# A change to a kernel

A Trainium2 kernel in raw Bass. Each change is traced through the code before it is run; then its result is given, and at the end why.

## The inputs

From the reference program:

~~~python
D_MODEL = 1024
BATCH = 1
SEQ = 256
DEPTH = 2
CHUNK = 64
N_META = 16
Q_BLOCK = 128
EPS = 1e-5
N_A_LAYERS = DEPTH // 2
N_B_LAYERS = DEPTH - N_A_LAYERS
DIFF_HEAD_DIM = 64
DIFF_HEADS = D_MODEL // (2 * DIFF_HEAD_DIM)
DIFF_V_DIM = 2 * DIFF_HEAD_DIM
ROPE_THETA = 500000.0
ROT_DIM = DIFF_HEAD_DIM // 4
MLA_HEADS = D_MODEL // 64
MLA_NOPE = 64
MLA_ROPE = 32
MLA_V = 64
Q_LORA = 3 * D_MODEL // 8
KV_LORA = D_MODEL // 4
MLA_ROPE_THETA = 10000.0
D_FF = 128 * ((8 * D_MODEL // 3 + 127) // 128)
CONV_W = 3
HEAD_DIM = 64
N_HEADS_A = D_MODEL // (2 * HEAD_DIM)
N_HEADS_B = D_MODEL // (2 * HEAD_DIM)
N_KV_B = N_HEADS_B // 4
N_HEADS_C = D_MODEL // HEAD_DIM
WINDOW_B = 128
DILATION_PAIRS = ((128, 1), (512, 4), (2048, 16))
BLOCK = 128
D_FF_2 = 4 * D_MODEL
EPS_2 = 1e-6
EVEN_IN_WIDTH = 3 * N_HEADS_A * HEAD_DIM + N_HEADS_B * HEAD_DIM + 2 * N_KV_B * HEAD_DIM
EVEN_MIX_WIDTH = (N_HEADS_A + N_HEADS_B) * HEAD_DIM
ODD_MIX_WIDTH = N_HEADS_C * HEAD_DIM
def setup_inputs(seed=0):
    out = dict(first_inputs(seed))
    for name, value in second_inputs(seed + 1).items():
        if name != "x":
            out[name + "_2"] = value
    return out
def setup_inputs(seed=0):
    import zlib
    import numpy as np
    out = dict(_drawn_inputs(seed))
    spreads = {}
    factors = {'a_sub_norm': 2.834,
     'kv_norm': 8.0,
     'kv_a_norm': 8.0,
     'b_attn_norm': 8.0,
     'b_q_a_norm': 8.0,
     'ffn_norm': 2.823,
     'ffn_conv_b': 8.0,
     'g_mix_2': 4.286,
     'a_q_gain_2': 8.0,
     'a_k_gain_2': 8.0,
     'b_q_gain_2': 8.0,
     'b_k_gain_2': 8.0,
     'c_q_gain_2': 8.0,
     'c_k_gain_2': 8.0,
     'b_sinks_2': 24.304}
    for name, (base, spread) in spreads.items():
        noise = np.random.default_rng([zlib.crc32(name.encode()), seed]).standard_normal(out[name].shape)
        drawn = base * np.exp(spread * noise) if base else spread * noise
        out[name] = __import__('jax').numpy.asarray(drawn.astype(out[name].dtype))
    for name, factor in factors.items():
        out[name] = (out[name] * factor).astype(out[name].dtype)
    return out
~~~

## The kernel

This version passes the check below. Parts that the changes do not touch are left out, as marked.

~~~python
from contextlib import ExitStack
import numpy as np
import concourse.bass as bass
from concourse import mybir
F32 = mybir.dt.float32
F32R = mybir.dt.float32r
ALU = mybir.AluOpType
ACT = mybir.ActivationFunctionType
AX = mybir.AxisListType
ds = bass.ds
P = 128
D = 1024
META = 16
SEQ = 256
T = META + SEQ
KC = D // P
# ... lines 17 to 20 left out
SPL = 2
# ... lines 22 to 42 left out
LINEARS = (
# ... lines 44 to 58 left out
    ("up0",      16, 1, 32,  8, 128,  256, META, SEQ, "relu2", "G"),
# ... lines 60 to 62 left out
    ("up1",      16, 1, 32,  8, 128,  256, META, SEQ, "relu2", "G"),
    ("down1",    16, 2,  8, 16, 128,  128, META, SEQ, "res",   "D"),
)
AFTER = {"a_o": ("ffn0",), "out0": ("b_attn", "kv"), "b_o": ("ffn1",), "out1": ("mix0",), "e_o": ("mlp0",),
         "down0": ("mix1",), "f_o": ("mlp1",)}
SCALED_BY = {"a_qk": "a_attn", "a_v": "a_attn", "in0": "ffn0", "dq": "b_attn", "dkv": "b_attn", "dkr": "b_attn",
             "uq": "q_a", "in1": "ffn1", "e_in": "mix0", "up0": "mlp0", "o_in": "mix1", "up1": "mlp1"}
SUM_AT = {"a_qk": ("a_attn", 1, 3), "in0": ("ffn0", 0, 5), "dq": ("b_attn", 0, 5), "in1": ("ffn1", 0, 5),
          "up0": ("mlp0", 1, 7), "up1": ("mlp1", 1, 7)}
# ... lines 72 to 86 left out
def stages():
    made, sizes, turn, freed = {}, [], 0, {"A": 0, "D": 0, "G": HEAD}
    before = None
    for name, n, spg, blocks, kcs, mw, row, first, tokens, kind, by in LINEARS:
        st = Part()
        st.name, st.slots, st.spg, st.blocks, st.kcs, st.mw = name, n, spg, blocks, kcs, mw
        st.first, st.n, st.kind, st.by = first, tokens, kind, by
        st.slot0, st.turn, st.before = len(sizes), turn, before
        st.per = row // mw
        st.width = [min(st.per, blocks - j * st.per) * mw if spg == 1 else mw for j in range(n)]
        if kind == "mix":
# ... lines 98 to 102 left out
            assert len(st.seq) == blocks and len(st.width) == n
        sizes += [kcs * w for w in st.width]
        st.step = 2 if spg == 2 else 1
        st.turns = blocks * st.step
        turn += st.turns
        st.freed = {}
        for e in by:
            st.freed[e] = freed[e]
            freed[e] += st.turns // len(by) if kind == "gated" else st.turns
            if kind == "mix":
                freed[e] += len(st.d_blocks) - st.turns if e == "D" else -len(st.d_blocks)
        st.freed_end = {e: freed[e] for e in by}
        st.per_body = 4 if spg == 2 else 4 * st.per
        st.banks = 8 if kind == "gated" else 4
        st.early, st.lin = LIN_BANKS.get(name, ((), tuple(range(st.banks))))
        st.loops = (n - 2) // 4 if (n - 2) // 4 >= 2 and kind not in ("mix", "out") else 0
# ... lines 119 to 124 left out
def ge(eng, sem, i, a, c):
    if isinstance(i, int):
        if i * a + c > 0:
            eng.wait_ge(sem, i * a + c)
    else:
        assert c > 0, c
        eng.wait_ge(sem, i * a + c)
def program(nc, tokens, weights, vecs, consts, even_bias, forget_w, out):
    ST, SIZES = stages()
    NSLOTS = len(SIZES)
    with ExitStack() as ctx:
        def sem(name):
            return ctx.enter_context(nc.semaphore(name))
# ... lines 138 to 156 left out
        rstd = sb("rstd", T)
# ... lines 158 to 196 left out
        def v_(name, k=0, parts=slice(0, P)):
            return vec[parts, VEC[name] + k:VEC[name] + k + 1]
# ... lines 199 to 233 left out
        rstd_made = sem("rstd_made")
# ... lines 235 to 242 left out
        lo_made = sem("lo_made")
# ... lines 244 to 251 left out
        x_rest = sem("x_rest")
# ... lines 253 to 264 left out
        ratioed = sem("ratioed")
        o_sq = sem("o_sq")
        cosed = sem("cosed")
        squared = sem("squared")
        ssq = sem("ssq")
# ... lines 270 to 275 stand in the diff
        def freed_by(st, turn):
            if st.kind == "gated":
                e, n = ("D", turn // 2 + 1) if turn % 2 == 0 else ("G", turn // 2 + 1)
                return [(freed[e], st.freed[e] + n)]
            if st.kind == "mix":
                kind = st.seq[turn][1]
                e, n = "D" if kind == "qk" else "A", sum(q[1] == kind for q in st.seq[:turn + 1])
# ... lines 283 to 297 left out
        def norm(gain, e, dim, src, chunks, first, n, dst=None):
            p = Part()
            p.gain, p.eps, p.dim, p.src, p.chunks = gain, e, dim, src, chunks
            p.first, p.n, p.dst, p.over = first, n, dst, rstd
            p.ssq, p.squared = take(ssq, chunks), take(squared, chunks - 1)
            p.summed, p.lned, p.rstd = take(summed, 1), take(lned, 1), take(rstd_made, 1)
            if src != "h":
                p.scaled = take(scaled, chunks)
                p.rounded, p.rest = take(x_rounded, chunks), take(x_rest, chunks)
            return p
        def raw_x(x, gain, first, n, among=1, nth=0, of=None):
            p = Part()
            p.x, p.gain, p.first, p.n, p.among, p.nth = x, gain, first, n, among, nth
            if of is None:
                p.rounded, p.rest = take(x_rounded, KC * among), take(x_rest, KC * among)
            else:
                p.rounded, p.rest = of.rounded, of.rest
# ... lines 315 to 317 left out
        def split_x(chunks, x="x"):
            p = Part()
            p.x = x
            p.rounded, p.rest = take(x_rounded, chunks), take(x_rest, chunks)
            p.turned = take(o_turned, chunks) if x == "x" else None
            return p
        def hcol(c, first, n):
            return h[:, c * T + first:c * T + first + n]
# ... lines 326 to 353 left out
        def pairs(o, name, stage, vwidth):
            a = Part()
            a.o, a.name, a.st, a.vwidth = o, name, ST[stage], vwidth
            a.last = len(a.st.seq) - 1
# ... lines 358 to 367 left out
        N, X = {}, {}
        N["a_attn"] = norm("a_attn", 0, D, "h", KC, 0, T)
        X["a_attn"] = raw_x("x", "a_attn", 0, T)
        for name in ("a_qk", "dkr", "uq"):
            st = ST[name]
            st.rope = take(roped, st.blocks)
            assert take(shuffled, st.blocks) == take(sined, st.blocks) == take(cosed, st.blocks) == st.rope
# ... lines 375 to 377 left out
        X["ffn0"] = raw_x("x2", "ffn0", 0, T)
# ... lines 379 to 383 left out
        for name in ("out0", "out1"):
            ST[name].unscaled = take(unscaled, ST[name].blocks)
        N["b_attn"] = norm("b_attn", 0, D, "h", KC, 0, T)
        X["b_attn"] = raw_x("x", "b_attn", 0, T, 2, 0)
        X["kv"] = raw_x("x2", "kv", 0, T, 2, 1, X["b_attn"])
# ... lines 389 to 394 left out
        N["ffn1"] = norm("ffn1", 0, D, "h", KC, 14, T - 14)
        X["ffn1"] = raw_x("x2", "ffn1", 14, T - 14)
        N["final"] = norm("final", 0, D, "h", KC, META, SEQ)
        N["mix0"] = Part()
# ... lines 399 to 405 stand in the diff
        X["mlp0"] = raw_x("x", "mlp0", META, SEQ)
        N["mix1"] = norm("mix1", 1, D, "h", KC, META, SEQ)
        X["mix1"] = raw_x("x", "mix1", META, SEQ)
        atO = pairs(oO, "O", "o_in", D)
        xO = split_x(KC, "x2")
        N["mlp1"] = norm("mlp1", 1, D, "h", KC, META, SEQ)
        X["mlp1"] = raw_x("x", "mlp1", META, SEQ)
        for name in ("down0", "down1"):
            ST[name].unscaled = take(unscaled, ST[name].blocks)
        GAIN = {"mix0": both}
        for name in ("in0", "in1", "up0", "up1"):
# ... lines 417 to 428 left out
        def unit_evicted(a, s):
            at = {0: (), 1: (0, 1)}.get(s, (s,))
            return [a.st.units.index(b) for b in at if b in a.st.units]
# ... lines 432 to 469 left out
        def from_x(p):
            return (lambda k, n: (x_tile(p, 0)[:, k * T:k * T + n], x_tile(p, 1)[:, k * T:k * T + n])), x_rest, \
                lambda k: p.rest + k + 1
        def from_raw(name):
            p = X[name]
            return (lambda k, n: (x_tile(p, 0)[:, k * T:k * T + n], x_tile(p, 1)[:, k * T:k * T + n])), x_rest, \
                lambda k: p.rest + raw_at(p, k)
# ... lines 477 to 479 left out
        src = {
# ... lines 481 to 486 left out
            "ukv": from_cols(oB2["c_hi"], oB2["c_lo"], T, x_rest, N["kv_a"].rest),
            "uq": from_cols(oB2["c_hi"], oB2["c_lo"], T, x_rest, N["q_a"].rest, 2),
            "b_o": from_x(xB),
            "e_in": from_raw("mix0"), "e_o": from_x(xE),
            "up0": from_raw("mlp0"), "up1": from_raw("mlp1"),
            "down0": from_cols(oG["g_hi"], oG["g_lo"], SEQ, g_rest, ST["up0"].g_rest),
            "down1": from_cols(oG["g_hi"], oG["g_lo"], SEQ, g_rest, ST["up1"].g_rest),
# ... lines 494 to 507 left out
        def norm_src(n, c):
            if n.src == "h":
                return hcol(c, n.first, n.n)
# ... lines 511 to 540 left out
        def ends(st, i, j):
            return isinstance(i, int) and j == st.slots - 1
# ... lines 543 to 546 left out
        def over(name):
            return N[SCALED_BY[name]].over
# ... lines 549 to 560 left out
        def _(sp):
            sp.dma_start(vec[:, :], vecs).then_inc(vecs_in, 16)
            def load(st, i, j):
                s = st.slot0 + j
                n = SIZES[s]
                ge(sp, lo_made, i, 8, 2 * (s - RAW + 1))
                at = (s % RAW) * SLOT
                row = weights[i * 4 + s:i * 4 + s + 1, :, 0:n] if isinstance(i, int) else \
                    weights[ds(i * 4 + s, 1), :, 0:n]
                row = row.rearrange("a p n -> (a p) n")
                if isinstance(i, int) and s == 0:
# ... lines 572 to 575 left out
                if isinstance(i, int) and s == 1:
# ... lines 577 to 584 left out
            last = ST["down1"]
            for k in range(KC):
                sp.wait_ge(freedD, last.freed["D"] + 2 * (k + 1))
                sp.dma_start(out[k], hcol(k, META, SEQ)).then_inc(stored, 16)
            sp.wait_ge(stored, 16 * KC)
        @block.tensor
        def _(pe):
# ... lines 592 to 596 left out
                pe.matmul(target, hi, xs[1], start=False, stop=False)
                return pe.matmul(target, lo, xs[0], start=False, stop=stop)
            def slot(st, i, j, first):
                operand, x_sem, x_at = src[st.name]
# ... lines 601 to 608 stand in the diff
                order = [(c, b) for c in range(st.kcs) for b in range(blocks)]
                if blocks > 2:
                    order = [(c, b) for b in range(blocks) for c in range(st.kcs)]
                waited = set()
                for c, b in order:
# ... lines 614 to 619 stand in the diff
                            for freeing, at in bank_before(st, bank_of(st, turn)):
                                pe.wait_ge(freeing, at)
                            if st.kind == "gated" and turn == 4:
                                pe.wait_ge(lned, N[SCALED_BY[st.name]].lned + 1)
                        elif st.kind == "gated":
                            if b == 0:
                                ge(pe, freedD, i, 4, st.freed["D"] + j - 3)
                            else:
                                ge(pe, gated, i, 4, st.freed["G"] + j - 3)
                        else:
                            for e in st.by:
                                ge(pe, freed[e], i, 4 * (1 if st.spg == 2 else st.per), st.freed[e] + turn - 3)
                    kc = jj * st.kcs + c
# ... lines 633 to 636 left out
                    if st.kind == "gated" and b == 1 and st.layer == 1:
# ... lines 638 to 642 left out
                    mm = passes(target, s, slice(w0, w0 + st.mw), xs, kc == 0, kc == st.spg * st.kcs - 1)
                    if c == st.kcs - 1:
                        mm.then_inc(done, 1)
                    if first and (j, c) == SUM_AT.get(st.name, ("", -1, 0))[1:] and b == blocks - 1:
                        norm_sum(N[SUM_AT[st.name][0]])
            def linear(st):
                if st.loops:
                    for j in range(4):
                        slot(st, 0, j, True)
                    with pe.Fori(1, st.loops) as i:
                        for j in range(4):
                            slot(st, i, j, False)
                    done_slots = 4 * st.loops
                else:
                    done_slots = 0
                for j in range(done_slots, st.slots):
                    slot(st, 0, j, done_slots == 0)
            def mixed_part(st, s, c):
                operand, x_sem, x_at = src[st.name]
                j, kind, m, b = st.seq[s]
                at, width, n = st.slot0 + j, st.width[j], KC * st.width[j]
                w0 = (b * KC + c) * P if kind == "qk" else c * width
                w1 = w0 + (P if kind == "qk" else width)
                half = 0 if w1 <= n // 2 else 1
                if c == 0 or half and w0 * 2 == n:
                    pe.wait_ge(lo_made, 2 * at + half + 1)
# ... lines 669 to 675 left out
                if kind == "qk":
# ... lines 677 to 685 left out
            def mixed_stage(st, a, x, out_st, n):
# ... lines 687 to 692 left out
                for s in range(2, a.last + 1):
# ... lines 694 to 709 left out
                for b in range(4):
                    for c in range(4):
                        out_part(out_st, a, b, c)
                    if b % 2:
                        pair_steps(a, a.last + 1 + b // 2)
                for b in range(4):
                    out_part(out_st, a, b, 4)
                for b in range(4):
                    out_part(out_st, a, b, 5)
                    if b == 1:
                        pair_steps(a, a.last + 3)
# ... lines 721 to 727 left out
            def out_part(st, a, k, c):
# ... lines 729 to 731 left out
                if c % 4 == 0:
                    pe.wait_ge(lo_made, 2 * s + (1 if k % 4 < 2 else 2))
                if c == 0:
# ... lines 735 to 737 left out
                    elif k < 4:
# ... lines 739 to 753 left out
            def turn_rstd(a):
                over_t = over(a.st.name)
                pe.wait_ge(rstd_made, N[SCALED_BY[a.st.name]].rstd + 1)
# ... lines 757 to 778 left out
            def pair_scores(a, n):
# ... lines 780 to 782 left out
                elif a.name == "O":
# ... lines 784 to 806 left out
            def pair_mix(a, n):
# ... lines 808 to 813 left out
                if n:
                    pe.wait_ge(x_rest, (xE if a.name == "E" else xO).rest + n)
# ... lines 816 to 819 left out
                                       a.o["PT"][:, at:at + cols], start=k == 0, stop=k == 1)
                mm.then_inc(mixed, 1)
            def norm_sum(n):
                pe.wait_ge(ssq, n.ssq + n.chunks)
                if n.lned:
# ... lines 825 to 831 stand in the diff
                for c in range(KC):
                    x = src["o_in"][0](c, SEQ)
                    hi, lo = oO["fg_hi"][:, c * 16:c * 16 + 16], oO["fg_lo"][:, c * 16:c * 16 + 16]
                    to = bank(7, 0, SEQ, slice(0, 16))
                    pe.matmul(to, hi, x[0], start=c == 0, stop=False)
# ... lines 837 to 851 left out
            def turn_v(a, unit):
# ... lines 853 to 861 left out
                for lo, n, col in widths:
                    for parts, view, shift, w in vT_of(a, unit, lo, n):
                        tr = pe.transpose(bank(7, col + shift, w, slice(0, n)), view,
# ... lines 865 to 935 left out
            def turn_o(a, x, b):
                first, banks = o_banks(a)
                to = first + b % banks
                if b >= banks:
                    pe.wait_ge(x_rest, x.rest + b + 1 - banks)
                elif a.maps == 2:
# ... lines 942 to 998 left out
            mixed_stage(ST["e_in"], atE, xE, ST["e_o"], N["final"])
            linear(ST["up0"])
            linear(ST["down0"])
            mixed_stage(ST["o_in"], atO, xO, ST["f_o"], N["mix1"])
            linear(ST["up1"])
            linear(ST["down1"])
        @block.scalar
        def _(act):
            def split(s0, i, half, st=None, turns=0):
                n = SIZES[s0] if not isinstance(i, int) else SIZES[s0 + 4 * i]
                if isinstance(i, int) and s0 == 0:
                    act.wait_ge((landed_first, landed[0])[half], 16)
                elif half == 0:
                    ge(act, landed[s0 % RAW], i, 16, 16 * (s0 // RAW + 1))
                    if st is not None:
                        ge(act, done, i, st.per_body, st.turn + turns)
# ... lines 1015 to 1024 left out
            def slot(st, i, j):
                pb = 2 if st.spg == 2 else 4 * st.per
                ks = blocks_of(st, i, j)
                if st.kind == "gated":
                    gated_tap(st, i, j)
                    if j or not isinstance(i, int):
                        gated_hi(st, i, j - 1)
                else:
                    for k in ks:
                        if st.kind in ("rope", "copy") and st.name != "dkr":
                            b = k % 4
                            ge(act, done, i, pb, st.turn + k + 1)
                            if st.kind == "rope":
                                ge(act, roped, i, pb, st.rope + k - 1)
# ... lines 1039 to 1042 left out
                        if st.kind == "kv":
                            ge(act, done, i, pb, st.turn + k + 1)
                            act.activation(oB["k"][0:64, k * T:k * T + T], bank(k % 4, 0, T, slice(0, 64)),
                                           ACT.Copy).then_inc(freedA, 1)
                        if st.kind == "relu2":
# ... lines 1048 to 1051 left out
                last = isinstance(i, int) and st.slot0 + 4 * i + j + SPL >= NSLOTS
# ... lines 1053 to 1094 left out
            def linear(st):
                if st.loops:
                    for j in range(4):
                        slot(st, 0, j)
                    with act.Fori(1, st.loops) as i:
                        for j in range(4):
                            slot(st, i, j)
                for j in range(4 * st.loops, st.slots):
                    slot(st, 0, j)
            def mixed_stage(st, a, x, n):
                for s in range(1, a.end + 1):
# ... lines 1106 to 1138 left out
                    if s <= a.last:
                        refill(st, s)
            def out_stage(st):
# ... lines 1142 to 1145 left out
                for k in range(8):
                    for name in AFTER[st.name]:
                        raw_hi(X[name], st, 0, k)
# ... lines 1149 to 1165 left out
            def second_rstd():
                n = N["mix0"]
# ... lines 1168 to 1170 left out
                act.activation(rstd2[:, :], ln_v[:, 0:SEQ], ACT.Exp, scale=-0.5).then_inc(rstd_made, 1)
# ... lines 1172 to 1214 left out
            def pair_probs(a, n):
                for e in range(2):
                    for t, (col, nk) in enumerate(((0, P), (P, SEQ))):
                        at, k = (n % 2 * 2 + e) * 384 + col, 4 * n + 2 * t + e
                        act.wait_ge(maxed, a.maxed + 4 * n + 2 * e + t + 1)
                        view = a.o["S"][:, at:at + nk]
                        act.activation(view, view, ACT.Exp, scale=-1.0, bias=nmax[:, k:k + 1],
# ... lines 1222 to 1229 left out
            def norm_rstd(n):
# ... lines 1231 to 1234 left out
                act.activation(n.over[:, 0:n.n], ln_v[:, 0:n.n], ACT.Exp, scale=-0.5).then_inc(rstd_made, 1)
# ... lines 1236 to 1239 left out
            def probs(a, u):
                for m in range(a.maps):
                    for t in range(2):
# ... lines 1243 to 1245 left out
                        view = a.o["S"][:, col:col + nk]
                        act.activation(view, view, ACT.Exp, scale=-1.0, bias=nmax[:, k:k + 1],
# ... lines 1248 to 1316 left out
            p = X["a_attn"]
            for c in range(KC):
                if c % 2 == 0:
                    act.wait_ge(tokens_in[c // 2], 16)
                act.activation(x_hi[:, c * T:c * T + T], hcol(c, 0, T), ACT.Copy, scale=gain_of(p, 0, c)).then_inc(x_rounded, 1)
# ... lines 1322 to 1350 left out
            act.preload_act_table(ACT.Silu)
            linear(ST["in1"])
            act.preload_act_table_set("natural_log_exp_and_others")
            act.wait_ge(gains_made, 1)
# ... lines 1355 to 1367 stand in the diff
            def split(s0, i, half):
                n = SIZES[s0] if not isinstance(i, int) else SIZES[s0 + 4 * i]
                ge(dve, hi_made, i, 8, 2 * s0 + half + 1)
                part(s0, half, n)
            def part(s0, half, n):
                a, b = (0, n // 2) if half == 0 else (n // 2, n)
                to, fr = (s0 % SPL) * SLOT, (s0 % RAW) * SLOT
                dve.tensor_tensor(w_lo[:, to + a:to + b], raw[:, fr + a:fr + b],
                                  w_hi[:, to + a:to + b].bitcast(F32), ALU.subtract).then_inc(lo_made, 1)
            def slot(st, i, j):
                pb = 2 if st.spg == 2 else 4 * st.per
                ks = ([j // 2] if j % 2 else []) if st.spg == 2 else \
                    list(range(j * st.per, j * st.per + st.width[j] // st.mw))
                if st.name in SCALED_BY and ks and ks[0] == 0 and isinstance(i, int):
                    dve.wait_ge(rstd_made, N[SCALED_BY[st.name]].rstd + 1)
                if st.kind == "gated":
                    gated_a(st, i, j)
                    if j or not isinstance(i, int):
                        gate(st, i, j - 1)
                    convolve(st, i, j)
                    if j or not isinstance(i, int):
                        gate_rest(st, i, j - 1)
                for k in ks:
                    b = bank_of(st, k * st.step) if st.kind != "gated" else None
                    if st.kind == "rope":
                        rotate(st, i, pb, k)
                    if st.kind == "res":
                        residual(st, i, pb, k)
                    if st.kind == "plain":
                        ge(dve, done, i, pb, st.turn + k + 1)
                        dve.tensor_tensor(blk(st.name, i, pb, k, st.n), bank(b, 0, st.n), over(st.name)[:, 0:st.n],
                                          ALU.mult).then_inc(freedD, 1)
                    if st.kind == "kv":
                        ge(dve, done, i, pb, st.turn + k + 1)
                        dve.tensor_copy(oB["vT"][64:P, k * T:k * T + T], bank(b, 0, T, slice(64, P))).then_inc(freedD, 1)
                    if st.kind == "relu2":
                        ge(dve, silued, i, pb, st.relued + k + 1)
                        ge(dve, g_rest, i, pb, st.g_rest + k - 1)
                        dve.tensor_tensor(oG["gate"][:, (k % 2) * SEQ:(k % 2 + 1) * SEQ], bank(b, 0, SEQ),
                                          oG["relu"][:, (k % 2) * SEQ:(k % 2 + 1) * SEQ], ALU.mult).then_inc(gated, 1)
                last = isinstance(i, int) and st.slot0 + 4 * i + j + SPL >= NSLOTS
                if ends(st, i, j):
                    for k in ks:
                        for name in AFTER.get(st.name, ()):
                            raw_lo(X[name], i, k)
                if not last:
                    split(st.slot0 + j + SPL, i, 0)
                    split(st.slot0 + j + SPL, i, 1)
                if not ends(st, i, j):
                    for k in ks:
                        for name in AFTER.get(st.name, ()):
                            raw_lo(X[name], i, k)
                if st.kind == "gated" and ends(st, i, j):
                    gate(st, i, j)
                    gate_rest(st, i, j)
                if st.kind == "relu2":
                    for k in ks:
                        ge(dve, g_rounded, i, pb, st.g_rounded + k + 1)
# ... lines 1426 to 1428 left out
            def residual(st, i, pb, k):
                ge(dve, done, i, pb * st.step, st.turn + (k + 1) * st.step)
                view = h[:, ds(i * (pb * T) + k * T + st.first, st.n)]
                add = bank(bank_of(st, k * st.step), 0, st.n)
                if st.spg == 2:
                    if st.name in ("down0", "down1"):
                        by = oG["rsq"][:, :]
                    else:
                        at = st.first - N[SCALED_BY["in" + st.name[-1]]].first
                        by = rstd[:, at:at + st.n] if st.name == "out0" else rstd[:, META - 14:META - 14 + SEQ]
                    part = rt[:, (k % 2) * T:(k % 2) * T + st.n]
                    dve.tensor_tensor(part, add, by, ALU.mult).then_inc(unscaled, 1)
                    ge(dve, unscaled, i, pb, st.unscaled + k + 1)
                    add = part
                dve.tensor_tensor(view, add, view, ALU.add).then_inc(freedD, st.step)
            def raw_lo(p, i, k):
                ge(dve, x_rounded, i, 2 * p.among, p.rounded + raw_at(p, k))
                cols = ds(i * (2 * T) + k * T, p.n)
                dve.scalar_tensor_tensor(x_tile(p, 1)[:, cols], h[:, ds(i * (2 * T) + k * T + p.first, p.n)], gain_of(p, i, k),
                                         x_tile(p, 0)[:, cols].bitcast(F32), ALU.mult, ALU.subtract).then_inc(x_rest, 1)
            def rotate(st, i, pb, k):
# ... lines 1450 to 1454 left out
                else:
                    ge(dve, freedA, i, pb, st.freed["A"] + k + 1)
                dve.stream_shuffle(shuf, tmp, SHUF[st.name]).then_inc(shuffled, 1)
                ge(dve, shuffled, i, pb, st.rope + k + 1)
# ... lines 1459 to 1462 left out
                ge(dve, sined, i, pb, st.rope + k + 1)
                ge(dve, cosed, i, pb, st.rope + k + 1)
# ... lines 1465 to 1474 left out
            def gated_a(st, i, j):
                lo = 2 if st.layer == 0 else 0
                at = (j % 2) * (T + 2) + lo
                ge(dve, done, i, 8, st.turn + 2 * j + 1)
                dve.tensor_tensor(oF["abuf"][:, at:at + st.n], bank(2 * j % st.banks, 0, st.n), rstd[:, 0:st.n],
                                  ALU.mult).then_inc(freedD, 1)
            def convolve(st, i, j):
# ... lines 1482 to 1487 left out
                ge(dve, tapped, i, 4, st.tapped + j + 1)
                for q in (1, 2):
                    if q == 2:
                        ge(dve, conved, i, 8, st.conved + 2 * j + 1)
                    dve.scalar_tensor_tensor(to, oF["abuf"][:, ab + q:ab + q + n], tap(q), to,
                                             ALU.mult, ALU.add).then_inc(conved, 1)
            def gate(st, i, j):
                n = T if st.layer == 0 else SEQ
                at = (j % 2) * T
                ge(dve, done, i, 8, st.turn + 2 * j + 2)
                ge(dve, silued, i, 4, st.silued + j + 1)
                dve.tensor_tensor(oF["gate"][:, at:at + n], bank((2 * j + 1) % st.banks, 0, n), oF["silu"][:, at:at + n],
                                  ALU.mult).then_inc(gated, 1)
            def gate_rest(st, i, j):
                n = T if st.layer == 0 else SEQ
                at, hid = (j % 2) * T, i * (4 * T) + j * T
                ge(dve, g_rounded, i, 4, st.g_rounded + j + 1)
                dve.tensor_tensor(oF["g_lo"][:, ds(hid, n)], oF["gate"][:, at:at + n],
                                  oF["g_hi"][:, ds(hid, n)].bitcast(F32), ALU.subtract).then_inc(g_rest, 1)
            def linear(st):
                if st.kind == "gated" and st.layer == 0:
                    for b in range(2):
                        dve.memset(oF["abuf"][:, b * (T + 2):b * (T + 2) + 2], 0.0).then_inc(dve_meta, 1)
                    dve.wait_ge(dve_meta, st.zeroed + 2)
                if st.loops:
                    for j in range(4):
                        slot(st, 0, j)
                    with dve.Fori(1, st.loops) as i:
                        for j in range(4):
                            slot(st, i, j)
                for j in range(4 * st.loops, st.slots):
                    slot(st, 0, j)
            def mixed_stage(st, a, x):
                for s in range(1, a.end + 1):
                    if s == 1:
                        if a.name == "E":
                            second_sums()
                        refill(st, 0)
                        if a.name == "E":
                            second_product()
# ... lines 1528 to 1537 stand in the diff
                           .then_inc(freedD, 1)
                    for k in pair_at(SCORES_AT, a, s):
                        pair_maxima(a, k)
                    for k in pair_at(TURN_AT, a, s):
                        pair_pt(a, k)
# ... lines 1543 to 1549 left out
                    if s <= a.last:
                        refill(st, s)
                    if s == a.last + 2:
                        for half in range(2):
                            whole(st.slot0 + st.slots + 2, half)
            def out_stage(st):
# ... lines 1556 to 1560 left out
                for k in range(4):
                    for name in AFTER[st.name]:
                        raw_lo(X[name], 0, k)
                for k in range(4, 8):
                    residual(st, 0, 4, k)
                    for name in AFTER[st.name]:
                        raw_lo(X[name], 0, k)
# ... lines 1568 to 1570 left out
                    whole(n0 + 5, half)
            def whole(slot_at, half):
                dve.wait_ge(hi_made, 2 * slot_at + half + 1)
                part(slot_at, half, SIZES[slot_at])
            def refill(st, s):
# ... lines 1576 to 1581 stand in the diff
                dve.wait_ge(summed, n.summed + 1)
                dve.tensor_tensor(xn[:, 0:SEQ], bank(5, 0, SEQ), rstd[:, 0:SEQ], ALU.mult).then_inc(second, 1)
                dve.wait_ge(second, 1)
                dve.tensor_tensor(xn[:, 0:SEQ], xn[:, 0:SEQ], rstd[:, 0:SEQ], ALU.mult).then_inc(second, 1)
            def second_product():
                dve.wait_ge(rstd_made, N["mix0"].rstd + 1)
                dve.tensor_tensor(rstd2[:, :], rstd2[:, :], rstd[:, 0:SEQ], ALU.mult).then_inc(second, 1)
# ... lines 1589 to 1592 left out
            def forget_step(s):
                def heads(tile, t):
                    return tile[:, 16 * t:16 * t + 16].unsqueeze(1).broadcast_to([P, 4, 16])
                if s == 3:
                    dve.wait_ge(fg_done, 1)
                    dve.tensor_tensor(oO["cs"][0:16, :], bank(7, 0, SEQ, slice(0, 16)), rstd[0:16, 0:SEQ], ALU.mult)\
# ... lines 1599 to 1621 left out
            def qk_store(a, u):
                s = a.st.units[u]
                dve.wait_ge(done, a.st.turn + s + 1)
                at = qk_block(a, u) * SEQ
                dve.tensor_tensor(a.o["qk"][:, at:at + SEQ], bank(bank_of(a.st, s), 0, SEQ), over(a.st.name)[:, 0:SEQ],
                                  ALU.mult).then_inc(freedD, 1)
            def head_scale(a, u):
                dve.wait_ge(n_rs, a.head + u + 1)
                m = qk_block(a, u)
                view = a.o["qk"][:, m * SEQ:m * SEQ + SEQ]
                dve.scalar_tensor_tensor(view, view, v_("e_qk" if a.name == "E" else "f_qk", m),
# ... lines 1633 to 1661 left out
            def pair_norm(a, n):
# ... lines 1663 to 1670 left out
                for e in range(2):
                    for t, (col, nk) in enumerate(((0, P), (P, SEQ))):
                        view = a.o["S"][:, (n % 2 * 2 + e) * 384 + col:(n % 2 * 2 + e) * 384 + col + nk]
                        op = dve.tensor_scalar(view, view, rden[:, 4 * n + 2 * t + e:4 * n + 2 * t + e + 1], None, ALU.mult)
                op.then_inc(normed, 1)
            def pair_lo(a, x, n):
                dve.wait_ge(x_rounded, x.rounded + n + 1)
                dve.tensor_tensor(x_tile(x, 1)[:, n * T:n * T + SEQ], bank(7, 0, SEQ),
                                  x_tile(x, 0)[:, n * T:n * T + SEQ].bitcast(F32), ALU.subtract).then_inc(x_rest, 1)
            def norm_scale(n):
                dve.wait_ge(rstd_made, n.rstd + 1)
                def scale(c):
                    ge(dve, x_rest, 0, 0, n.rest + max(0, c - 2))
                    dve.scalar_tensor_tensor(xn[:, (c % 3) * T:(c % 3) * T + n.n], norm_src(n, c), v_(n.gain, c), n.over[:, 0:n.n],
                                             ALU.mult, ALU.mult).then_inc(scaled, 1)
                def rest(c):
                    hi, lo = norm_dst(n, c)
                    dve.wait_ge(x_rounded, n.rounded + c + 1)
                    dve.tensor_tensor(lo, xn[:, (c % 3) * T:(c % 3) * T + n.n], hi.bitcast(F32),
                                      ALU.subtract).then_inc(x_rest, 1)
                scale(0)
                for c in range(1, n.chunks):
                    scale(c)
                    rest(c - 1)
                rest(n.chunks - 1)
            def mlp_scale(n):
                dve.wait_ge(rstd_made, n.rstd + 1)
                dve.tensor_tensor(oG["rsq"][:, :], rstd[:, 0:SEQ], rstd[:, 0:SEQ], ALU.mult).then_inc(rsq_made, 1)
# ... lines 1699 to 1742 left out
            def x_rest_of(a, x, b):
# ... lines 1744 to 1747 left out
                if a.maps == 2:
                    dve.scalar_tensor_tensor(lo, ps_x, lam[:, 6:7], hi.bitcast(F32), ALU.mult, ALU.subtract).then_inc(x_rest, 1)
                else:
                    dve.tensor_tensor(lo, ps_x, hi.bitcast(F32), ALU.subtract).then_inc(x_rest, 1)
            def meta_queries(a, u):
# ... lines 1753 to 1756 left out
                if u == a.meta_at[0]:
                    dve.wait_ge(pe_meta, a.mp + 1)
                    s3 = bank(7, 0, 256, slice(0, META)).rearrange("p (h k) -> p h k", k=META)
                    dve.tensor_reduce(ln_v[0:META, 0:16], s3, AX.X, ALU.max).then_inc(dve_meta, 1)
                    dve.wait_ge(dve_meta, at + 1)
                    dve.tensor_tensor(m3, s3, stat(16, 0), ALU.subtract).then_inc(dve_meta, 1)
                if u == 3:
                    dve.wait_ge(act_meta, a.ma + 1)
                    dve.tensor_reduce(ln_v[0:META, 16:32], m3, AX.X, ALU.add).then_inc(dve_meta, 1)
# ... lines 1766 to 1773 left out
            def meta_squares(a, g):
# ... lines 1775 to 1782 left out
                dve.tensor_reduce(a.o["ost"][0:META, 12 * g + 8:12 * g + 12], sq_m.rearrange("p (h c) -> p h c", c=P),
                                  AX.X, ALU.add).then_inc(dve_meta, 1)
# ... lines 1785 to 1820 left out
            for c in range(KC):
                if c % 2 == 0:
                    dve.wait_ge(tokens_in[c // 2], 16)
                raw_lo(X["a_attn"], 0, c)
# ... lines 1825 to 1839 left out
            dve.tensor_scalar(lam[:, 6:7], v_("sub"), 1.0 - LAM_INIT, None, ALU.mult).then_inc(dve_meta, 1)
            dve.tensor_tensor(both[:, :], vec[:, VEC["final"]:VEC["final"] + KC], vec[:, VEC["mix0"]:VEC["mix0"] + KC],
                              ALU.mult).then_inc(gains_made, 1)
            dve.wait_ge(consts_in, 16)
            dve.wait_ge(rstd_made, N["a_attn"].rstd + 1)
            dve.tensor_tensor(oA["cosr"][:, :], c_("cosA", 0, T), rstd[:, :], ALU.mult).then_inc(tabled, 1)
            dve.tensor_tensor(oA["sinr"][:, :], c_("sinA", 0, T), rstd[:, :], ALU.mult).then_inc(tabled, 1)
# ... lines 1847 to 1856 left out
            norm_scale(N["kv_a"])
            linear(ST["uq"])
            linear(ST["ukv"])
            attend(atB, xB)
            linear(ST["b_o"])
# ... lines 1862 to 1868 stand in the diff
            linear(ST["down0"])
            mixed_stage(ST["o_in"], atO, xO)
            out_stage(ST["f_o"])
            linear(ST["up1"])
# ... lines 1873 to 1875 left out
        def _(pool):
            def squares(n, ready, at, step=1, with_gain=False):
                if n.summed:
                    pool.wait_ge(summed, n.summed)
                for c in range(n.chunks):
# ... lines 1881 to 1884 left out
                    view = norm_src(n, c)
                    if with_gain:
                        if c:
                            pool.wait_ge(finals, 3 * c - 1)
                        pool.tensor_scalar(hg, view, v_(n.gain, c), None, ALU.mult).then_inc(finals, 1)
                    if c == 0:
                        pool.tensor_tensor(acc[:, 0:n.n], view, view, ALU.mult).then_inc(ssq, 1)
                        if with_gain:
                            pool.wait_ge(finals, 1)
                            pool.tensor_tensor(acc2[:, :], hg, hg, ALU.mult).then_inc(finals, 1)
                        continue
                    pool.wait_ge(ssq, n.ssq + c)
                    pool.tensor_tensor(sq[:, 0:n.n], view, view, ALU.mult).then_inc(squared, 1)
                    pool.wait_ge(squared, n.squared + c)
                    pool.tensor_tensor(acc[:, 0:n.n], acc[:, 0:n.n], sq[:, 0:n.n], ALU.add).then_inc(ssq, 1)
                    if with_gain:
                        pool.wait_ge(finals, 3 * c)
                        pool.tensor_tensor(hg, hg, hg, ALU.mult).then_inc(finals, 1)
                        pool.wait_ge(finals, 3 * c + 1)
                        pool.tensor_tensor(acc2[:, :], acc2[:, :], hg, ALU.add).then_inc(finals, 1)
            def cosines(st):
                def one(i, k):
                    if st.name == "dkr":
                        pool.wait_ge(freedD, st.freed["D"] + 1)
                    else:
                        ge(pool, freedA, i, 8, st.freed["A"] + k + 1)
                    ge(pool, roped, i, 8, st.rope + k - 1)
# ... lines 1912 to 1914 left out
                for k in range(st.blocks):
# ... lines 1916 to 1944 left out
            pool.wait_ge(k_rope, 4)
            residual_squares(N["ffn1"], ST["b_o"])
            squares(N["final"], freedD, ST["out1"].freed["D"], ST["out1"].step, with_gain=True)
            pool.wait_ge(done, ST["e_in"].turn)
# ... lines 1949 to 1963 stand in the diff
            pool.dma_start(oO["fg"][:, :], forget_w).then_inc(fg_in, 16)
            pool.memset(oO["lf"][:, :], 0.0).then_inc(zeroed, 1)
            residual_squares(N["mlp1"], ST["f_o"])
def pack_weights(w):
    ST, SIZES = stages()
    packed = np.zeros((len(SIZES), P, SLOT), np.float32)
    for st in ST.values():
        m = w[st.name]
        for j in range(st.slots):
            if st.kind == "out":
# ... lines 1974 to 1976 left out
            if st.kind == "mix":
# ... lines 1978 to 1988 left out
            rows = slice(part * st.kcs * P, (part + 1) * st.kcs * P)
            sub = m[rows, lo:lo + st.width[j]].reshape(st.kcs, P, st.width[j])
            packed[st.slot0 + j, :, :st.kcs * st.width[j]] = sub.transpose(1, 0, 2).reshape(P, -1)
# ... lines 1992 to 2032 left out
def pack_vectors(i):
# ... lines 2034 to 2037 left out
    for name, v in (("a_attn", i["a_attn_norm"]), ("kv", i["kv_norm"]), ("b_attn", i["b_attn_norm"]),
                    ("final", i["final_norm"]), ("kv_a", i["kv_a_norm"]), ("q_a", i["b_q_a_norm"]),
# ... lines 2040 to 2054 left out
def kernel(**inputs):
# ... lines 2056 to 2063 left out
    w = {
# ... lines 2065 to 2071 left out
        "up0": i["w_up_2"][0], "down0": i["w_down_2"][0],
        "o_in": odd[:, :2048], "o_in_v": odd[:, 2048:3072], "f_o": i["w_out_odd_2"][0],
        "up1": i["w_up_2"][1], "down1": i["w_down_2"][1],
# ... lines 2075 to 2082 left out
    args = [nc.dram_tensor("in_" + k, a.shape, F32, kind="ExternalInput").ap() for k, a in arrays.items()]
    out = nc.dram_tensor("out", (KC, P, SEQ), F32, kind="ExternalOutput").ap()
# ... lines 2085 to 2088 left out
~~~

## The check

Each version is built for the chip and then run in the instruction-level simulator with its race detector on. The run must end, and the outputs must be finite and agree with the reference within bounds. A version can fail by a data race, a semaphore race, a deadlock, NaN or inf, wrong values, a read of memory that it has not written, or a refusal by the build. The simulator fills memory that was never written with NaN and refuses most reads of bytes that still belong to an earlier tile. The race detector takes semaphore waits and drains, with what follows from them, as order. Queue order serves between TensorE's matmuls and transposes, except in the row-tile case below; on another engine it does not order a compute instruction's write after an earlier compute instruction's read, whatever the distance. It also counts as data races, when nothing orders them, two engines on one PSUM bank and 32-partition quadrant, reads included; two matmuls from different row tiles of one tiling mode into one bank and quadrant; and two Pool instructions in which different Q7 cores both read or both write the same 16 partitions, the cores being counted from each operand's start partition. A wait on an engine's compute instruction covers its earlier compute instructions. Most reads of SBUF or PSUM bytes last written under another tensor's name are refused, padding included.

## Change 1, to the kernel above

~~~diff
--- before.py
+++ after.py
@@ -270,6 +270,7 @@
         k_rope = sem("k_rope")
         zeroed = sem("zeroed")
         finals = sem("finals")
+        rebased = sem("rebased")
         set_up = sem("set_up")
         k2_zeroed = sem("k2_zeroed")
         freed = {"A": freedA, "D": freedD, "G": gated}
@@ -399,7 +400,7 @@
         N["mix0"].summed, N["mix0"].lned, N["mix0"].rstd = take(summed, 1), take(lned, 1), take(rstd_made, 1)
         N["mix0"].over = rstd2
         X["mix0"] = raw_x("x", "mix0", META, SEQ)
-        FINAL_END = 2 + 3 * (KC - 1) + 2 * KC
+        GAINED = 2 + 3 * (KC - 1)
         atE = pairs(oE, "E", "e_in", 640)
         xE = split_x(KC, "x2")
         N["mlp0"] = norm("mlp0", 1, D, "h", KC, META, SEQ)
@@ -601,8 +602,9 @@
                 s = st.slot0 + j
                 jj = j % st.spg
                 blocks = len(range(0, st.width[j], st.mw))
-                if (s > 0 or not isinstance(i, int)):
-                    ge(pe, lo_made, i, 8, 2 * (s + 1))
+                halved = st.kcs % 2 == 0 and blocks <= 2
+                if s > 0 or not isinstance(i, int):
+                    ge(pe, lo_made, i, 8, 2 * s + (1 if halved else 2))
                 k0 = j * blocks if st.spg == 1 else j // 2
                 if st.width[j] < st.width[0]:
                     k0 = j * st.per
@@ -614,6 +616,8 @@
                     turn = (k0 + b) * st.step
                     if isinstance(i, int) and s == 0 and b == 0 and c % 4 == 0:
                         pe.wait_ge(lo_made, c // 4 + 1)
+                    elif halved and b == 0 and 2 * c == st.kcs:
+                        ge(pe, lo_made, i, 8, 2 * s + 2)
                     if b not in waited:
                         waited.add(b)
                         if first and turn < st.banks:
@@ -825,7 +829,7 @@
                     pe.wait_ge(lned, n.lned)
                 pe.matmul(bank(4, 0, n.n), ones[:, :], acc[:, 0:n.n], start=True, stop=True).then_inc(summed, 1)
             def gain_sum():
-                pe.wait_ge(finals, FINAL_END - 2 * KC)
+                pe.wait_ge(finals, GAINED)
                 pe.matmul(bank(5, 0, SEQ), ones[:, :], acc2[:, :], start=True, stop=True).then_inc(summed, 1)
             def forget_gate():
                 pe.wait_ge(gate_d, 1)
@@ -1355,13 +1359,13 @@
             linear(ST["out1"])
             mixed_stage(ST["e_in"], atE, xE, N["final"])
             out_stage(ST["e_o"])
+            linear(ST["up0"])
             norm_rstd(N["mlp0"])
-            linear(ST["up0"])
             linear(ST["down0"])
             mixed_stage(ST["o_in"], atO, xO, N["mix1"])
             out_stage(ST["f_o"])
+            linear(ST["up1"])
             norm_rstd(N["mlp1"])
-            linear(ST["up1"])
             linear(ST["down1"])
         @block.vector
         def _(dve):
@@ -1528,10 +1532,12 @@
                         else:
                             dve.wait_ge(rstd_made, N["mix1"].rstd + 1)
                             forget_weights()
+                    for u in unit_evicted(a, s) if s <= a.last else []:
+                        qk_store(a, u)
                     if a.name == "O":
                         forget_step(s)
-                    for u in unit_evicted(a, s) if s <= a.last else []:
-                        qk_store(a, u)
+                    elif 6 <= s < 6 + KC:
+                        rebase(s - 6)
                     if s <= a.last and st.seq[s][1:3] == ("qk", V_BLOCK[st.name]):
                         dve.wait_ge(done, st.turn + s + 1)
                         dve.tensor_tensor(a.o["vT"][:, :], bank(bank_of(st, s), 0, SEQ), over(st.name)[:, 0:SEQ], ALU.mult)\
@@ -1576,6 +1582,9 @@
                 for slot_at, half in refills(st, s):
                     dve.wait_ge(hi_made, 2 * slot_at + half + 1)
                     part(slot_at, half, SIZES[slot_at])
+            def rebase(c):
+                view = hcol(c, META, SEQ)
+                dve.scalar_tensor_tensor(view, view, v_("final", c), rstd[:, 0:SEQ], ALU.mult, ALU.mult).then_inc(rebased, 1)
             def second_sums():
                 n = N["mix0"]
                 dve.wait_ge(rstd_made, N["final"].rstd + 1)
@@ -1862,7 +1871,7 @@
             linear(ST["in1"])
             linear(ST["out1"])
             mixed_stage(ST["e_in"], atE, xE)
-            dve.wait_ge(finals, FINAL_END)
+            dve.wait_ge(rebased, KC)
             out_stage(ST["e_o"])
             linear(ST["up0"])
             mlp_scale(N["mlp0"])
@@ -1949,15 +1958,6 @@
             for g in range(4):
                 pool.dma_start(oE["bias"][:, g * 4 * 384:(g + 1) * 4 * 384].rearrange("p (h c) -> p h c", h=4),
                                even_bias[4 * g:4 * g + 4].rearrange("h p c -> p h c")).then_inc(bias_in[g], 16)
-            pool.wait_ge(rstd_made, N["final"].rstd + 1)
-            pool.wait_ge(x_rest, X["mix0"].rest + KC)
-            for c in range(KC):
-                view = hcol(c, META, SEQ)
-                pool.tensor_scalar(view, view, v_("final", c), None, ALU.mult).then_inc(finals, 1)
-            for c in range(KC):
-                pool.wait_ge(finals, FINAL_END - 2 * KC + c + 1)
-                view = hcol(c, META, SEQ)
-                pool.tensor_tensor(view, view, rstd[:, 0:SEQ], ALU.mult).then_inc(finals, 1)
             residual_squares(N["mlp0"], ST["e_o"])
             residual_squares(N["mix1"], ST["down0"])
             pool.wait_ge(done, ST["o_in"].turn)
~~~

### Trace

1. Hunks in order.
 - A semaphore `rebased` is added.
 - `FINAL_END` gives way to `GAINED = 2 + 3 * (KC - 1)`, which is 23.
 - PE `slot` waits for half of a slot's `lo_made`, with a second wait inside the loop, when `halved`.
 - `gain_sum` waits `finals` at `GAINED`.
 - ACT moves `norm_rstd(N["mlp0"])` after `linear(ST["up0"])`, and `norm_rstd(N["mlp1"])` after `linear(ST["up1"])`.
 - DVE `mixed_stage` moves `qk_store` ahead of `forget_step`, and calls `rebase(s - 6)` in the E stage.
 - `rebase` writes `h` columns on DVE.
 - DVE waits `rebased` instead of `finals`.
 - Pool loses two waits and sixteen instructions on `h`.

2. `GAINED`. Old `FINAL_END` is 2 + 21 + 16 = 39, and `FINAL_END - 2 * KC` is 23, the same number. In `squares` with gain, c = 0 gives `finals` 2 and each of c = 1..7 adds 3, so the end is 23. `gain_sum` is unchanged in meaning. With the Pool rebase gone, 23 is also the last value of `finals`. No printed wait asks for more.

3. The `halved` wait. Does PE read a weight column of half 1 before it is made? DVE `part` for half 0 covers columns 0 to n/2, with n = kcs * width. For `up0`, kcs = 8 and width = 256, so n = 2048 and half 0 ends at column 1024, which is chunk c = 4. With blocks = 2 the order is chunk-outer: (0,0),(0,1),...,(3,1),(4,0). At (4,0), b = 0 and 2 * 4 == 8, so PE waits `2 * s + 2` there. Chunks 0..3 lie in columns 0..1023, half 0, covered by `2 * s + 1`. For `down0`, kcs = 16, one block, width 128: the second wait falls at c = 8, column 1024 of 2048, also exact. With blocks above 2 or kcs odd, the old full wait stays. For s = 0 the `c // 4` branch is untouched. Inside a Fori the wait is `i * 8 + 2 * s + 1`, positive, as `ge` asserts. This hunk holds.

4. `rebase` on DVE. Its operands are `h` and `rstd` in SBUF, with a [P,1] pointer scalar `v_("final", c)`, all starting at partition 0, the same form as `norm_scale`. Is a write to `h` ordered after the readers of the old `h`? ACT's rounding of `mix0` is covered, since `raw_lo` waits `x_rounded` first. Pool's squares of `final` are read before `finals` 23, then PE's `gain_sum`, then `summed`, which `second_sums` waits for at s = 1. DVE's own `raw_lo` reads end in `x_rest`, which PE waits for before `e_in` matmuls, and `qk_store` waits `done`. So those reads are ordered before s = 6.

5. Calls of `rebase`: s = 6 to 13 gives c = 0..7, eight increments, and `dve.wait_ge(rebased, KC)` needs 8. That needs `a.end` of at least 13 for E; the value lies in left-out lines. After the wait, `out_stage` residuals read the new `h`, and Pool's `residual_squares` of `mlp0` follows those residuals by name, its body being left out. Nothing printed breaks here.

6. ACT order at `up0`. Who consumes the result of `norm_rstd(N["mlp0"])`, and when? DVE `slot` prints: `if st.name in SCALED_BY and ks and ks[0] == 0 and isinstance(i, int): dve.wait_ge(rstd_made, N[SCALED_BY[st.name]].rstd + 1)`. `SCALED_BY` has `"up0": "mlp0"`. For `up0`: n = 16, spg = 1, mw = 128, row = 256, per = 2, loops = (16 - 2) // 4 = 3. DVE first calls `slot(st, 0, 0)`: i is the int 0, ks = [0, 1], ks[0] = 0. So DVE stops at slot 0 until `rstd_made` reaches the `mlp0` value. The later `mlp_scale` wait does not replace this one.

7. Can another increment fill that count? `take(rstd_made, 1)` is drawn for `final`, then `mix0`, then `mlp0`, in that order, and `mix1` and `mlp1` come later. `norm_rstd` and `second_rstd` on ACT are the printed increments, and the later ones follow on the same ACT stream. So only `norm_rstd(N["mlp0"])` supplies it, and ACT now issues that after all 16 slots of `up0`.

8. Can ACT finish those 16 slots while DVE stands at slot 0? Let S be `up0`'s `slot0`. `lo_made` comes only from DVE `part`. In slot 0 `split(st.slot0 + 0 + SPL, ...)` makes S + 2 and stands after the blocked wait, so on arrival `lo_made` is at most 2 * (S + 2), slots S and S + 1 being done. One loop body covers four slots and raises each `landed` by 16, with a static `s % RAW` address, so RAW is 4. SP's load of slot s waits `2 * (s - RAW + 1)`: S + 5 needs 2 * (S + 2), met; S + 6 needs 2 * (S + 3), never met. ACT at j = 4 (i = 1, j = 0) calls for S + 6, and its `split` waits `landed[s0 % RAW]`. That load never comes, so ACT is stuck at or before this point.

9. PE sees an earlier stop of the same kind: slot S + 2 waits `lo_made` 2 * (S + 2) + 1, one above the stalled count. PE has by then issued slots S and S + 1 and the norm sum at (1, 7), so `summed` arrives, but nobody on ACT takes it. The relu2 lines of ACT are left out; they are not needed, since the printed `landed` wait already closes the cycle. Before the change ACT ran `norm_rstd` first: slots S and S + 1 were ready, PE reached the norm sum, and DVE got its count.

10. The cycle is: DVE waits `rstd_made` from ACT; ACT waits in `linear(up0)` for a load; SP waits `lo_made` from DVE. No engine of the three can move. `up1` repeats it with `mlp1`, never reached. Pool and the DVE h changes offer no way out, as none of them increments `rstd_made` or `lo_made`.

11. Weighing. The halved waits, `GAINED` and the `rebase` ordering hold on the printed lines; E's `a.end` is unseen. The stall at the first `up0` slot is certain on every schedule, since every link is an in-order wait on one engine's stream. No race or wrong value was found earlier in the program. The forecast is that the run hangs around the start of `up0`, with the simulator stopping in a deadlock.

Verdict before the run: it deadlocks (chance of passing: 3 in 100).

### Result

The version deadlocked.

~~~text
DeadlockException: Deadlock detected!
simulate(): machine quiescent with 8 timeline(s) still parked — deadlock:
  Core 0: DVE waits for ACT, ACT waits for DVE.
  The program has branches, so an instruction said to be still to come may never run.
  Core 0: DVE is stuck at I-14938 (EventSemaphore, just before kernel.py:1410): rstd_made (Sem146) is 8 and must be >= 9. ACT I-11890 (Activation, kernel.py:1239) would add 1, but comes 132 instructions after I-11631, where ACT is stuck; 2 more instructions would add to it.
  Core 0: ACT is stuck at I-11631 (Activation, kernel.py:1076): gated (Sem161) is 50 and must be >= 51. DVE I-14939 (TensorTensor, kernel.py:1410) would add 1, but comes 1 instruction after I-14938, where DVE is stuck; 47 more instructions would add to it.
  Core 0: PL is stuck at I-16510 (TensorTensor, kernel.py:1900): freedD (Sem156) is 144 and must be >= 146. DVE I-15224 (TensorTensor, kernel.py:1447) would add 2, but comes 130 instructions after I-14938, where DVE is stuck; 35 more instructions would add to it.
  Core 0: SP is stuck at I-16626 (FusedRegOps, just before kernel.py:576): lo_made (Sem155) is 242 and must be >= 244. DVE I-14944 (TensorTensor, kernel.py:1379) would add 1, but comes 4 instructions after I-14938, where DVE is stuck; 123 more instructions would add to it.
  Core 0: PE is stuck at I-6141 (EventSemaphore, just before kernel.py:597): lo_made (Sem155) is 242 and must be >= 243. DVE I-14944 (TensorTensor, kernel.py:1379) would add 1, b
~~~

## Trying a fix

Steps 6 to 10 found it. DVE holds `rstd_made` at 8 of 9 and ACT's adding instruction lies 132 ahead; ACT itself stops sooner than the `landed` wait, on `gated` 50 of 51, which DVE adds one instruction after its wait. `norm_rstd` must precede `up0` and, likewise, `up1`.

~~~diff
--- before.py
+++ after.py
@@ -1360,11 +1360,11 @@
             mixed_stage(ST["e_in"], atE, xE, N["final"])
             out_stage(ST["e_o"])
+            norm_rstd(N["mlp0"])
             linear(ST["up0"])
-            norm_rstd(N["mlp0"])
             linear(ST["down0"])
             mixed_stage(ST["o_in"], atO, xO, N["mix1"])
             out_stage(ST["f_o"])
+            norm_rstd(N["mlp1"])
             linear(ST["up1"])
-            norm_rstd(N["mlp1"])
             linear(ST["down1"])
         @block.vector
~~~

ACT issues `norm_rstd` before it needs any `gated` count, and PE reaches the norm sum with slots S and S + 1 already split, so DVE receives its ninth `rstd_made`; `up1` gets the same order. No count or space changes. `rebase` and the halved waits stay. The new order of `qk_store` and `forget_step` in the O stage had not been reached, and part of it is left out, so a hidden fault there is the main risk. Chance of passing: 88 in 100.

The patched version passed the check.

The run confirms that with `norm_rstd` ahead of `up0` and `up1` the cycle is gone, and the rest of the change passes beside it; it was not run on a chip. The patch cures the fault but gives up both deferrals of `norm_rstd`. So "`norm_rstd` must precede `up0`" says too much: another place is the wait in DVE `slot`, since the printed relu2 product reads no `rstd`, and `mlp_scale` has its own wait. Neither of the two moves was tested alone.

## Why change 1 failed

The rule comes from the code and the message: a stalled wait holds back everything behind it on that engine, so two waits form a cycle when each needs an increment that stands behind the other. In the passing kernel `norm_rstd` came first on ACT and needed nothing from behind DVE's wait. A chip would hang as well, since the waits themselves are circular (not run); the Trainium skill's "Debugging Trainium Hangs" names unsatisfiable semaphore waits as a cause.

The trace in hindsight. The forecast was right. Steps 6 and 7 decided it.

Step 10 is false in one link: "ACT waits in `linear(up0)` for a load". ACT waits on `gated`, which DVE itself supplies, so the cycle is DVE and ACT alone; SP is a follower. Step 1 miscounts: Pool loses three wait lines, not two, since `pool.wait_ge(finals, FINAL_END - 2 * KC + c + 1)` in the second loop goes as well; nothing in the forecast rests on it. The relu2 lines of ACT, which step 9 rightly did not need to forecast a deadlock, only bring ACT's stop forward; that stop, at kernel.py:1076, is in a left-out line, so the `gated` wait is known from the message alone.

The `lo_made` counts hold: 242 is `2 * (S + 2)` with S = 119, SP needs 244 and PE 243, as steps 8 and 9 derived. Step 5's doubt is settled already by the failing run: DVE had passed its wait for `rebased` at 8 before it stopped in `up0`. The patched version's pass adds that the O stage runs with `qk_store` ahead of `forget_step`.

To carry over. When a producer is moved behind a loop on its own engine, look on the consumer engine for any remaining wait on it, and check whether the producer's loop needs, directly or through other engines, something that comes after that wait.
